# A change to a kernel

A Trainium2 kernel in raw Bass. Each change is traced through the code before it is run; then its result is given, and at the end why.

## The inputs

From the reference program:

~~~python
D_MODEL = 1024
BATCH = 1
SEQ = 256
DEPTH = 2
DEC_BATCH = 8
DEC_SEQ = 4
PAST_LEN = 1024
PAGE_SIZE = 128
HEAD_DIM = 64
N_HEADS = D_MODEL // HEAD_DIM
H_SB = N_HEADS // 2
H_MOBA = N_HEADS - H_SB
MOBA_BLOCK = 256
MOBA_TOPK = 3
NSA_HQ = N_HEADS
NSA_HKV = 4
NSA_GROUP = NSA_HQ // NSA_HKV
CMP_BLOCK = 32
CMP_STRIDE = 16
CMP_HIDDEN = 256
SLC_BLOCK = 64
SLC_TOPK = 16
WINDOW = 512
D_FF = ((8 * D_MODEL + 3 * 256 - 1) // (3 * 256)) * 256
ROPE_THETA = 10000.0
NORM_EPS = 1e-6
SB_QBLOCK = 128
GATHER_QBLOCK = 16
N_EVEN = (DEPTH + 1) // 2
N_ODD = DEPTH // 2
EVEN_IN = 3 * N_HEADS * HEAD_DIM
ODD_IN = NSA_HQ * HEAD_DIM + 6 * NSA_HKV * HEAD_DIM + 3 * NSA_HQ
NEG_BIG = -1e30
FORCE_SCORE = 1e9
kernel_name = 'hybrid_stickbreak_moba_nsa_step'
_drawn_inputs = setup_inputs
def setup_inputs(seed: int = 0) -> dict:
    key = jax.random.key(seed)
    ks = jax.random.split(key, 24)
    n_pages = PAST_LEN // PAGE_SIZE
    n_pool = (5 * DEC_BATCH * n_pages + 3) // 4
    win_eff = min(WINDOW, PAST_LEN)
    f32 = jnp.float32
    def nrm(k, shape, scale=1.0):
        return jax.random.normal(k, shape, f32) * scale
    def gain(k, shape):
        return 1.0 + 0.02 * jax.random.normal(k, shape, f32)
    page_table = jax.random.permutation(ks[0], n_pool)[:DEC_BATCH * n_pages].reshape(DEC_BATCH, n_pages).astype(jnp.int32)
    return {
        'x_prompt': nrm(ks[1], (BATCH, SEQ, D_MODEL)),
        'x_sample': nrm(ks[2], (DEC_BATCH, DEC_SEQ, D_MODEL)),
        'cache_kv0': nrm(ks[3], (N_EVEN, n_pool, PAGE_SIZE, 2, N_HEADS, HEAD_DIM)),
        'cache_kv1': nrm(ks[4], (N_ODD, n_pool, PAGE_SIZE, 4, NSA_HKV, HEAD_DIM)),
        'state_win': nrm(ks[5], (N_ODD, DEC_BATCH, win_eff, 2, NSA_HKV, HEAD_DIM)),
        'page_table': page_table,
        'g_mix0': gain(ks[6], (N_EVEN, D_MODEL)),
        'w_in0': nrm(ks[7], (N_EVEN, D_MODEL, EVEN_IN), D_MODEL ** -0.5),
        'g_q0': gain(ks[8], (N_EVEN, HEAD_DIM)),
        'g_k0': gain(ks[9], (N_EVEN, HEAD_DIM)),
        'w_out0': nrm(ks[10], (N_EVEN, N_HEADS * HEAD_DIM, D_MODEL), (N_HEADS * HEAD_DIM) ** -0.5),
        'g_mix1': gain(ks[11], (N_ODD, D_MODEL)),
        'w_in1': nrm(ks[12], (N_ODD, D_MODEL, ODD_IN), D_MODEL ** -0.5),
        'g_q1': gain(ks[13], (N_ODD, HEAD_DIM)),
        'g_k1': gain(ks[14], (N_ODD, 3, HEAD_DIM)),
        'cmp_pe': nrm(ks[15], (N_ODD, 2, CMP_BLOCK, HEAD_DIM), 0.1),
        'cmp_w1': nrm(ks[16], (N_ODD, 2, CMP_BLOCK * HEAD_DIM, CMP_HIDDEN), (CMP_BLOCK * HEAD_DIM) ** -0.5),
        'cmp_w2': nrm(ks[17], (N_ODD, 2, CMP_HIDDEN, HEAD_DIM), CMP_HIDDEN ** -0.5),
        'w_out1': nrm(ks[18], (N_ODD, NSA_HQ * HEAD_DIM, D_MODEL), (NSA_HQ * HEAD_DIM) ** -0.5),
        'g_ffn': gain(ks[19], (DEPTH, D_MODEL)),
        'w_gu': nrm(ks[20], (DEPTH, D_MODEL, 2 * D_FF), D_MODEL ** -0.5),
        'w_down': nrm(ks[21], (DEPTH, D_FF, D_MODEL), D_FF ** -0.5),
    }
def setup_inputs(seed=0):
    import zlib
    import numpy as np
    out = dict(_drawn_inputs(seed))
    spreads = {}
    factors = {'g_mix0': 2.722,
     'g_q0': 8.0,
     'g_k0': 5.224,
     'g_mix1': 2.819,
     'g_q1': 8.0,
     'g_k1': 4.141,
     'g_ffn': 2.985,
     'cmp_pe': 4.449}
    for name, (base, spread) in spreads.items():
        noise = np.random.default_rng([zlib.crc32(name.encode()), seed]).standard_normal(out[name].shape)
        drawn = base * np.exp(spread * noise) if base else spread * noise
        out[name] = __import__('jax').numpy.asarray(drawn.astype(out[name].dtype))
    for name, factor in factors.items():
        out[name] = (out[name] * factor).astype(out[name].dtype)
    return out
~~~

## The kernel

This version passes the check below. Parts that the changes do not touch are left out, as marked.

~~~python
from contextlib import ExitStack
import concourse.bass as bass
from concourse import mybir
import numpy as np
F32 = mybir.dt.float32
I32 = mybir.dt.int32
ALU = mybir.AluOpType
ACT = mybir.ActivationFunctionType
AX = mybir.AxisListType.X
P = 128
D = 1024
KD = D // P
TP, NB, NQ = 256, 8, 4
TS = NB * NQ
T = TP + TS
PAST, PAGE = 1024, 128
NPG = PAST // PAGE
HD, NH, NKV = 64, 16, 4
DFF = 2816
FT = DFF // P
N0 = 3 * NH * HD
# ... lines 22 to 29 left out
EPS = 1e-6
SC = HD ** -0.5
NEG = -1e30
WT = (P, P, TS)
# ... lines 34 to 45 stand in the diff
    c = {}
    c["ident"] = np.eye(P)
    c["mean"] = np.full((P, P), 1.0 / D)
    r = np.arange(P)
# ... lines 50 to 87 left out
def trunk(nc, off, x_prompt, x_sample, cache_kv0, cache_kv1, state_win, page_table, w_in0, w_out0, w_in1, w_out1,
# ... lines 89 to 91 left out
    with ctx:
        def sb(name, cols, dt=F32, rows=P):
            return ctx.enter_context(nc.sbuf_tensor(name, [rows, cols], dt))
        def sem(name):
            return ctx.enter_context(nc.semaphore(name))
        hT = sb("hT", KD * T)[:].rearrange("p (k t) -> p k t", t=T)
        xT = sb("xT", KD * T)[:].rearrange("p (k t) -> p k t", t=T)
        oT = xT
        ring = sb("ring", SLOTS * SLOTW)[:].rearrange("p (s n) -> p s n", s=SLOTS)
        proj_t = sb("proj", 3 * N0)
# ... lines 102 to 106 left out
        qT = sb("qT", KD * T)[:].rearrange("p (k t) -> p k t", t=T)
        kT = sb("kT", KD * T)[:].rearrange("p (k t) -> p k t", t=T)
        x2T, sqT = qT, kT
        big = sb("big", 2 * 8 * 512)
        KT = big[:].rearrange("p (b i n) -> p b i n", b=2, i=8)
        actT = big[:, 0:FT * T].rearrange("p (f t) -> p f t", t=T)
        KC = big[:].rearrange("p (b i o n) -> p b i o n", b=2, i=8, o=8)
        XTp = big[:, 0:8 * P].rearrange("p (i o n) -> p i o n", i=8, o=8)
        PTp = big[:, 2048:4096].rearrange("p (b n) -> p b n", b=2)
        R = sb("rows", 4 * RW)[:].rearrange("p (r n) -> p r n", r=4)
        pq = sb("pq", 2944)
        qb0 = pq[:, 0:2048].rearrange("p (b i c) -> p b i c", b=NB, i=8)
        PT0 = pq[:, 0:2304].rearrange("p (y c n) -> p y c n", y=2, c=9)
        qb1 = pq[:, 0:1024].rearrange("p (b i c) -> p b i c", b=NB, i=2)
# ... lines 121 to 128 stand in the diff
        vc = sb("vc", NB * KVW)[:].rearrange("p (b n) -> p b n", b=NB)
        kcp = sb("kcp", NKV * NCP)[:].rearrange("p (h n) -> p h n", h=NKV)
        vcp = sb("vcp", KVW)
        w2 = sb("w2", 4 * HD)[:].rearrange("p (k h n) -> p k h n", k=2, h=2)
        ct = sb("ct", sum(n for _, n in off.values()))
        gc = sb("gc", 4 * KD)
# ... lines 135 to 138 left out
        rst = R[:, 3, 0:T]
        smp_t = sb("smp", 2 * P)
        smp = smp_t[:].rearrange("p (b n) -> p b n", b=2)
        pages = sb("pages", NB * NPG, I32, 1)
# ... lines 143 to 148 left out
        ps = [ctx.enter_context(nc.psum_tensor(f"ps{i}", [P, 512], F32)) for i in range(8)]
# ... lines 150 to 154 left out
        def rep(ap, axis, n):
            a = ap.unsqueeze(axis)
            shape = list(a.shape)
            shape[axis] = n
            return a.broadcast_to(shape)
        s_page, s_x, s_first, s_const, s_kv, s_out, s_w1 = (sem(n) for n in ("s_page", "s_x", "s_first", "s_const", "s_kv", "s_out", "s_w1"))
        s_slot = [sem(f"s_slot{i}") for i in range(SLOTS)]
        s_half = [sem(f"s_half{i}") for i in range(SLOTS)]
        x_t, x_e, y_t, y_e = sem("x_turned"), sem("x_kept"), sem("y_turned"), sem("y_kept")
        n_sq = [sem(f"squares{i}") for i in range(4)]
        n_ac = [sem(f"squares_summed{i}") for i in range(4)]
        n_ps = [sem(f"meansq{i}") for i in range(4)]
        n_rc = [sem(f"recip{i}") for i in range(4)]
        n_rs = [sem(f"rstd{i}") for i in range(4)]
        n_x = [sem(f"normed{i}") for i in range(4)]
        L2 = range(2)
        in_p, in_e, in_q = ([sem(f"{n}{i}") for i in L2] for n in ("in_done", "in_kept", "in_sample_kept"))
        q_rc, q_rs, q_d = [sem(f"qk_recip{i}") for i in L2], [sem(f"qk_rstd{i}") for i in L2], [sem(f"roped{i}") for i in L2]
        t_p, t_e = [sem(f"qk_turned{i}") for i in L2], [sem(f"qk_kept{i}") for i in L2]
        a_s, a_g, a_m = [sem(f"pscores{i}") for i in L2], sem("psigmoids"), [sem(f"pmax{i}") for i in L2]
        a_e, a_w, a_t = [sem(f"pexp{i}") for i in L2], [sem(f"pweights{i}") for i in L2], [sem(f"pturned{i}") for i in L2]
        a_te, a_pv, a_oe = [sem(f"pkept{i}") for i in L2], [sem(f"pvdone{i}") for i in L2], [sem(f"pokept{i}") for i in L2]
        qb_z, qb_d = [sem(f"qb_zero{i}") for i in L2], [sem(f"qb_ready{i}") for i in L2]
        k_p, k_a, k_d = ([sem(f"{n}{i}") for i in range(3)] for n in ("k_turned", "k_kept_act", "k_kept_dve"))
        k_s, k_n = [sem(f"dscores{i}") for i in L2], [sem(f"dnew{i}") for i in L2]
        r_sg, r_ps = sem("dsigmoids"), [sem(f"scores_read{i}") for i in L2]
        r_m, r_e = [sem(f"dmax{i}") for i in L2], [sem(f"dexp{i}") for i in L2]
        r_w, r_t, r_te = [sem(f"dweights{i}") for i in L2], [sem(f"dturned{i}") for i in L2], [sem(f"dkept{i}") for i in L2]
        v_c, v_x = [sem(f"pv_chunk{i}") for i in L2], [sem(f"heads_picked{i}") for i in L2]
        v_t, v_e = [sem(f"o_turned{i}") for i in L2], [sem(f"o_kept{i}") for i in L2]
        i_m, i_e, i_w, i_p = sem("cmp_max"), sem("cmp_exp"), sem("cmp_probs"), sem("importance")
        i_r = sem("importance_read")
        c_b, c_be, c_h, c_he, c_w, c_we = (sem(n) for n in ("cmp_bias", "cmp_bias_kept", "cmp_hidden", "cmp_silu", "cmp_out", "cmp_kept"))
# ... lines 188 to 197 stand in the diff
        ROPED = ([(1, 512, 8, 0), (3, 1536, 8, 1)],
                 [(0, 0, 8, 2), (1, 512, 8, 2), (2, NQ1, 4, 3), (3, NQ1 + 2 * KVW, 4, 4), (4, NQ1 + 4 * KVW, 4, 5)])
        def full_chunks(l, pos):
            return sum(nin[l][n] == 512 for n in IN_ORDER[l][:pos + 1])
# ... lines 202 to 205 left out
        for i, n in enumerate(IN_ORDER[0]):
# ... lines 207 to 252 left out
        for kind, b in order:
            plan.append(((kind, b),) + ((k_p[2], 6 * (b + 1)) if kind == "k1" else (v_c[1], 2 * (b // 2) + 2)))
        ffn_plan(1)
        place, landed, fill = {}, {}, [0] * SLOTS
        landed_half, fill_half = {}, [0] * SLOTS
        ringed = [e for e in plan if e[2]]
        def n_dmas(name):
            return {"k0": 4, "v0": 4, "gu": 2, "cmp": NPG, "k1": NPG // 2 + 1, "v1": NPG // 2 + 1}.get(name[0], 1)
        for i, e in enumerate(ringed):
            s = i % SLOTS
            fill[s] += 16 * n_dmas(e[0])
            place[e[0]], landed[e[0]] = s, fill[s]
            if e[0][0] in ("k1", "v1"):
                fill_half[s] += 16 * (NPG // 2)
                landed_half[e[0]] = fill_half[s]
        def take(eng, *name):
            s = place[name]
            eng.wait_ge(s_slot[s], landed[name])
# ... lines 271 to 281 stand in the diff
        def page(eng, b, pg):
            return bass.ds(eng.value_load(pages[0:1, b * NPG + pg:b * NPG + pg + 1], min_val=0,
                                          max_val=cache_kv0.shape[1] - 1), 1)
        def page_jobs1(slot, kind, b):
            c = cache_kv1[0].rearrange("g s kv h d -> g s kv (h d)")
            return [(slot[:, r * KVW:(r + 1) * KVW], (c, b, r, 2 + (kind == "v1"))) for r in range(NPG)]
        def kept_k1(eng, b, i):
            if b % 2 == 0 and i % 2 == 1:
                eng.wait_ge(k_d[2], 3 * (b // 2) + i // 2 + 1)
            else:
                eng.wait_ge(k_a[2], 9 * (b // 2) + (3 + i + 1 if b % 2 else i // 2 + 1))
        block = ctx.enter_context(nc.Block())
        @block.sync
        def _(sp):
            n_first = off["group"][0]
            sp.dma_start(ct[:, 0:n_first], consts[:, 0:n_first]).then_inc(s_first, 16)
            for t in range(2):
                sp.dma_start(proj[:, t, 0:D], x_prompt[0, t * P:(t + 1) * P, :]).then_inc(s_x, 16)
            sp.dma_start(proj[0:TS, 2, 0:D], x_sample.rearrange("b q d -> (b q) d")).then_inc(s_x, 16)
            sp.dma_start(gc[:], gcol).then_inc(s_first, 16)
            sp.dma_start(pages[:], page_table.rearrange("b n -> (b n)").unsqueeze(0)).then_inc(s_page, 16)
            def late_constants():
                sp.dma_start(ct[:, n_first:], consts[:, n_first:]).then_inc(s_const, 16)
                sp.dma_start(gr[:], grow).then_inc(s_const, 16)
                sp.dma_start(pec[:], pecol).then_inc(s_const, 16)
                sp.dma_start(w2[:, :, :, :], cmp_w2[0].rearrange("k (h p) n -> p k h n", p=P)).then_inc(s_const, 16)
            sp.wait_ge(s_page, 16)
# ... lines 309 to 329 stand in the diff
                if kind == "w1r":
                    if name[1] == 0:
                        sp.wait_ge(t_p[0], 12)
                        sp.wait_ge(s_kv, 48)
                        for t in range(3):
                            sp.dma_start(proj[:, t, 0:8 * CH].rearrange("p (i n) -> p i n", n=CH),
                                         w1_h[:, t // 2, 8 * (t % 2):8 * (t % 2) + 8, :]).then_inc(s_w1, 16)
                    else:
                        sp.wait_ge(a_pv[0], NH)
                        for t in range(2):
                            sp.dma_start(proj[:, t, 8 * CH:12 * CH].rearrange("p (i n) -> p i n", n=CH),
                                         w1_h[:, 1, 8 + 4 * t:12 + 4 * t, :]).then_inc(s_w1, 16)
                    continue
                if i >= SLOTS:
# ... lines 344 to 350 stand in the diff
                if kind == "in":
                    l, n = name[1:]
                    w = nin[l][n]
                    jobs = [(slot[:, 0:8 * w].rearrange("p (k n) -> p k n", k=8), w_in[l][:, :, n * 512:n * 512 + w])]
                elif kind == "out":
                    l, n = name[1:]
                    jobs = [(slot.rearrange("p (k n) -> p k n", k=8), w_out[l][:, :, n * 512:(n + 1) * 512])]
                elif kind == "gu":
                    l, n = name[1:]
                    w = w_gu[l].rearrange("(k p) n -> p k n", p=P)
                    d = slot.rearrange("p (k n) -> p k n", k=8)
                    jobs = [(d[:, :, j * 256:(j + 1) * 256], w[:, :, j * DFF + n * 256:j * DFF + (n + 1) * 256])
                            for j in range(2)]
                elif kind == "down":
# ... lines 365 to 388 left out
                for dst, src in jobs:
                    if isinstance(src, tuple):
                        c, b, pg, part = src
                        src = c[page(sp, b, pg), :, part, :].rearrange("g s n -> (g s) n")
                    sp.dma_start(dst, src).then_inc(s_slot[s], 16)
        @block.tensor
        def _(pe):
            mm = nc.tensor.matmul
# ... lines 397 to 413 left out
            def mean_cols(i):
                pe.wait_ge(n_ac[i], 1)
                mm(ps[7][:, 0:T], C("mean"), sqT[:, 0, :], start=True, stop=True).then_inc(n_ps[i], 1)
            def project_in(l):
                for i, n in enumerate(IN_ORDER[l]):
                    w = nin[l][n]
                    src = take(pe, "in", l, n)[:, 0:8 * w].rearrange("p (k n) -> p k n", k=8)
# ... lines 421 to 423 left out
                    for t in range(2):
                        for k in range(KD):
                            if i == 0 and t == 0:
                                pe.wait_ge(n_x[2 * l], k + 1)
# ... lines 428 to 440 left out
            def turn_qk(l, lo, hi):
# ... lines 442 to 454 left out
                if hi < 11 or l == 0:
                    pe.wait_ge(t_e[l], hi)
            def prompt0():
                def scores(j):
# ... lines 459 to 466 left out
                    for e in range(2):
                        mm(ps[e][:, P:3 * P], q[e][:, P:2 * P], k[e][:, 0:2 * P], start=True, stop=True).then_inc(a_s[0], 1)
# ... lines 469 to 495 left out
            def decode_k0():
                pe.wait_ge(qb_d[0], 1)
                for cc in range(17):
                    if cc < 16:
                        src = take(pe, "k0", cc)
# ... lines 501 to 550 left out
            def values0(bp, quarter):
                if quarter == 0 and bp >= 1:
                    pe.wait_ge(v_x[0], bp)
                src = take(pe, "v0", bp, quarter)
                for r in range(2):
                    c = quarter * 2 + r
                    for b2 in range(2):
                        q = 32 * (2 * (bp % 2) + b2)
                        for y in range(2):
                            lo = b2 * 64 + y * 32
                            a = (b2 * 2 + r) * D + y * 512
                            last = mm(ps[5][lo:lo + 32, :], PT0[:, y, c, q:q + 32], src[:, a:a + 512], start=c == 0, stop=False)
                if quarter == 3:
                    for b2 in range(2):
                        q = 32 * (2 * (bp % 2) + b2)
                        for y in range(2):
                            lo = b2 * 64 + y * 32
                            last = mm(ps[5][lo:lo + 32, :], PT0[0:TS, y, 8, q:q + 32],
                                      proj[0:TS, 2, 2 * D + y * 512:2 * D + (y + 1) * 512], start=False, stop=True)
                last.then_inc(v_c[0], 1)
            def project_out(l):
                for n in range(2):
                    src = take(pe, "out", l, n).rearrange("p (k n) -> p k n", k=8)
                    for j in range(4):
                        i = n * 4 + j
                        if i >= 4:
                            pe.wait_ge(o_e[l], i - 3)
                        for k in range(KD):
# ... lines 579 to 628 stand in the diff
                pe.wait_ge(c_he, 4 * b + 2)
                if b >= 1:
                    pe.wait_ge(c_we, 2 * b)
                for par in range(2):
                    for kp in range(2):
                        for hf in range(2):
                            h = 2 * kp + par
                            last = mm(ps[6][par * 64:par * 64 + 64, kp * NCS:(kp + 1) * NCS], w2[:, 0, hf, :],
                                      hid[:, hf, h * NCS:(h + 1) * NCS], start=hf == 0, stop=hf == 1)
                last.then_inc(c_w, 1)
            def second_v(b):
                pe.wait_ge(c_he, 4 * b + 4)
                pe.wait_ge(c_we, 2 * b + 1)
                for h in range(NKV):
                    for hf in range(2):
                        last = mm(ps[6][0:NCS, P + h * HD:P + (h + 1) * HD], hid[:, hf, h * NCS:(h + 1) * NCS], w2[:, 1, hf, :],
# ... lines 645 to 689 left out
            def compress_prompt():
                for k in range(2):
# ... lines 692 to 694 left out
                    src = take(pe, "w1", k).rearrange("p (i n) -> p i n", i=16)
# ... lines 696 to 768 left out
            def compressed_and_new(g):
                if g >= 1:
                    pe.wait_ge(r_ps[1], g)
                for b2 in range(2):
                    b, lo = 2 * g + b2, 64 * b2
# ... lines 774 to 796 left out
            def importance(g):
# ... lines 798 to 800 left out
                mm(ps[4][:, 0:64], C("group"), R[:, 2, (g % 2) * 256:(g % 2) * 256 + 64], start=True, stop=True).then_inc(i_p, 1)
            def turn_weights1(g):
# ... lines 803 to 805 left out
                for i in range(4):
# ... lines 807 to 809 left out
                    if i < 3:
                        for c in range(4):
                            j = 4 * i + c
                            src = R[:, 0, j * P:(j + 1) * P] if j < 8 else R[:, 1, (j - 8) * P:(j - 7) * P]
# ... lines 814 to 820 left out
            def values1(g):
# ... lines 822 to 824 left out
                src = [take(pe, "v1", 2 * g + b2) for b2 in range(2)]
# ... lines 826 to 854 left out
            pe.wait_ge(c_we, 2 * NB)
# ... lines 856 to 869 left out
            for b in range(2):
                src = take(pe, "k1", b)
# ... lines 872 to 874 left out
            for g in range(4):
                if g < 3:
                    src = take(pe, "k1", 2 * g + 2)
# ... lines 878 to 885 left out
                if g < 3:
                    compressed_and_new(g + 1)
                    src = take(pe, "k1", 2 * g + 3)
# ... lines 889 to 900 left out
            pe.wait_ge(d_e[1], KD)
# ... lines 902 to 907 left out
        def _(act):
# ... lines 909 to 920 left out
            def project_in(l):
# ... lines 922 to 932 left out
                for i, n in enumerate(IN_ORDER[l]):
                    w = nin[l][n]
                    b = (i % 2) * 3
                    for t in range(2):
                        act.wait_ge(in_p[l], 3 * i + t + 1)
                        f(proj[:, t, n * 512:n * 512 + w], ps[b + t][:, 0:w], ACT.Copy, scale=rt[:, t:t + 1]).then_inc(in_e[l], 1)
                    act.wait_ge(in_p[l], 3 * i + 3)
                    if w == 512:
# ... lines 941 to 943 left out
                        f(smp[:, full % 2, :], ps[b + 2][:, 0:P], ACT.Copy, scale=rt[:, 2:3]).then_inc(in_e[l], 1)
                    else:
                        f(proj[0:TS, 2, n * 512:n * 512 + w], ps[b + 2][0:TS, 0:w], ACT.Copy, scale=rt[0:TS, 2:3]).then_inc(in_e[l], 1)
# ... lines 947 to 983 left out
            def prompt0():
                def probs(h):
                    b = h % 2
                    act.wait_ge(a_s[0], h + 1)
                    if h < 8:
# ... lines 989 to 991 left out
                        f(R[:, 1, b * 384:b * 384 + 384], ps[b][:, 0:384], ACT.Sigmoid, scale=-SC).then_inc(a_g, 1)
                    else:
                        act.wait_ge(a_m[0], h - 7)
                        for t, (lo, hi) in enumerate(((0, 128), (128, 384))):
                            last = f(R[:, 1, b * 384 + lo:b * 384 + hi], R[:, 0, b * 384 + lo:b * 384 + hi], ACT.Exp,
                                     scale=SC, bias=st[:, 8 * b + 2 + t:8 * b + 3 + t], accum_out=st[:, 8 * b + 4 + t:8 * b + 5 + t])
# ... lines 998 to 1049 left out
                    if i % 3 < 2:
                        last = copy(PT0[:, y, c0:c0 + 4, :], v)
                    else:
                        last = copy(PT0[0:TS, y, 8, :], v[0:TS, 0, :])
                    last.then_inc(r_te[0], 1)
# ... lines 1055 to 1071 stand in the diff
                    act.wait_ge(k_p[1], 8 * bb + 2 * i + 1)
                    if bb >= 2:
                        act.wait_ge(c_h, 4 * (bb - 1))
                    x = ps[2][:, :].rearrange("p (n o r) -> p o n r", o=8, r=2)
# ... lines 1076 to 1079 left out
                if bb >= 1 and i % 2 == 1:
# ... lines 1081 to 1085 left out
                    f(hid[:, j % 2, :], ps[j % 2][:, 0:NKV * NCS], ACT.Silu, bias=cb[:, j:j + 1]).then_inc(c_he, 1)
# ... lines 1087 to 1163 left out
            for j in range(4):
# ... lines 1165 to 1167 left out
                f(hidp[:, j, :], ps[PCMP_BANKS[j]][:, 0:NKV * NCP], ACT.Silu, bias=cb[:, j:j + 1]).then_inc(p_he, 1)
# ... lines 1169 to 1185 left out
            for t in range(3):
                for j in range(2):
                    act.wait_ge(y_t, 2 * t + j + 1)
                    if t == 0 and j == 0:
                        act.wait_ge(s_kv, 48 + 16 * 5 + 16 * NB)
                    copy(proj[0:WT[t], t, j * 512:(j + 1) * 512], ps[2 * t + j][0:WT[t], :]).then_inc(y_e, 1)
        @block.vector
        def _(dve):
            v = nc.vector
            chained = [0]
            def link(ins):
                chained[0] += 1
                ins.then_inc(ch, 1)
                dve.wait_ge(ch, chained[0])
            tt, ts = v.tensor_tensor, v.tensor_scalar
            def sum_squares(i):
                for k in range(0, KD, 2):
                    dve.wait_ge(n_sq[i], k + 2)
                    last = tt(sqT[:, k, :], sqT[:, k, :], sqT[:, k + 1, :], ALU.add)
                link(last)
                tt(sqT[:, 0, :], sqT[:, 0, :], sqT[:, 2, :], ALU.add)
                link(tt(sqT[:, 4, :], sqT[:, 4, :], sqT[:, 6, :], ALU.add))
                tt(sqT[:, 0, :], sqT[:, 0, :], sqT[:, 4, :], ALU.add).then_inc(n_ac[i], 1)
            def norm_rows(i):
                sum_squares(i)
                dve.wait_ge(n_ps[i], 1)
# ... lines 1212 to 1218 stand in the diff
                dve.wait_ge(n_rs[i], 1)
            def norm_rope(l):
                A, B = R[:, 0, 0:512], R[:, 1, 0:512]
                h0 = 0
                for gi, (n, c, H, g) in enumerate(ROPED[l]):
# ... lines 1224 to 1232 left out
                    for x in two:
                        last = ts(x, x, 1.0 / HD, EPS, ALU.mult, ALU.add)
# ... lines 1235 to 1239 left out
                    for t in range(3):
# ... lines 1241 to 1250 left out
                        tt(X, a, b, ALU.add).then_inc(q_d[l], 1)
# ... lines 1252 to 1310 left out
            def rows0(g):
# ... lines 1312 to 1324 left out
                tt(S[:, PAST:PAST + TS], ps[4][:, 32:64], C("newneg0", g * TS, (g + 1) * TS), ALU.add).then_inc(r_ps[0], 1)
# ... lines 1326 to 1338 left out
            def pick(l, i):
# ... lines 1340 to 1343 left out
                A = R[:, 2, 512:512 + H * HD]
                link(tt(A.rearrange("p (h d) -> p h d", h=H), ps[5][:, 0:H * HD].rearrange("p (h d) -> p h d", h=H),
                        rep(C(f"head{l}"), 2, HD), ALU.mult))
                v.reduce_sum(osm[:, i % 2, :], A.rearrange("p (h d) -> p d h", h=H), AX).then_inc(v_x[l], 1)
            def project_out(l):
                for i in range(KD):
# ... lines 1350 to 1388 stand in the diff
                    h0a, h0b = hT[:, 2 * cg, 0:HT], hT[:, 2 * cg, HT:T]
                    h1, h1a, h1b = hT[:, 2 * cg + 1, :], hT[:, 2 * cg + 1, 0:HT], hT[:, 2 * cg + 1, HT:T]
                    h1 = h1.rearrange("p (t n) -> p t n", t=2)
                    dve.wait_ge(d_p[l], 7 * cg + 3)
                    v.tensor_copy(u2, m[1])
                    link(tt(h0a, h0a, m[1], ALU.add))
                    tt(h0a, h0a, m[2], ALU.add)
                    dve.wait_ge(d_p[l], 7 * cg + 6)
                    link(tt(u2, u2, m[6], ALU.add))
                    tt(u4, u2, m[5], ALU.add)
                    tt(u3, u2, m[7], ALU.add)
                    link(tt(h1b, h1b, m[5], ALU.add))
                    tt(h0b, h0b, u4, ALU.add)
                    link(tt(h1, h1, rep(u3, 1, 2), ALU.add))
                    if last == 3:
                        dve.wait_ge(d_p[l], 7 * cg + 7)
                        tt(h0b, h0b, m[3], ALU.add).then_inc(d_e[l], 1)
                    else:
# ... lines 1407 to 1424 stand in the diff
                        sum_weights(cg + 1)
                    add_down(cg)
            def compress(n):
                bb, i = n // 8, n % 8
# ... lines 1429 to 1431 left out
                if bb < NB and i < 4:
# ... lines 1433 to 1522 left out
            def rows1(g):
# ... lines 1524 to 1534 left out
                tt(W[:, WIN:WIN + TS], ps[3][:, 96:128], new, ALU.add).then_inc(r_ps[1], 1)
# ... lines 1536 to 1546 left out
            for k in range(KD):
                ts(xT[:, k, :], hT[:, k, :], gc[:, k:k + 1], None, ALU.mult).then_inc(n_x[0], 1)
# ... lines 1549 to 1583 left out
        def _(pool):
            flat_state = state_win[0].rearrange("b w two h d -> b w (two h d)")
            flat_win = win_sample[0].rearrange("b w two h d -> b w (two h d)")
            pool.memset(pq[:], 0.0).then_inc(qb_z[0], 1)
            def spread(l):
                for i, n in enumerate(IN_ORDER[l]):
# ... lines 1590 to 1595 left out
                        last.then_inc(in_q[l], 1)
            def scale_by_gain(i, dst, ready):
                for k in range(KD):
                    pool.wait_ge(ready, k + 1)
# ... lines 1600 to 1612 stand in the diff
            pool.wait_ge(in_q[0], full_chunks(0, 5))
            kv = kv0_prompt[0, 0].rearrange("(t p) two h d -> t p (two h d)", p=P)
            for t in range(2):
                pool.dma_start(kv[t], proj[:, t, D:N0]).then_inc(s_kv, 16)
            pool.dma_start(kv0_sample[0].rearrange("b q two h d -> (b q) (two h d)"), proj[0:TS, 2, D:N0]).then_inc(s_kv, 16)
            pool.wait_ge(t_e[0], 12)
            pool.wait_ge(qb_z[0], 1)
            for p in range(8):
                for e in range(2):
                    h = 2 * (p % 4) + e
                    last = nc.gpsimd.tensor_copy(qb0[e * 64:e * 64 + 64, :, p, h * NQ:(h + 1) * NQ],
                                                 qT[e * 64:e * 64 + 64, p, TP:T].rearrange("p (b q) -> p b q", q=NQ))
            last.then_inc(qb_d[0], 1)
            for b in range(NB):
# ... lines 1627 to 1630 left out
            for i in range(16):
                for k in range(2):
# ... lines 1633 to 1640 left out
                    nc.gpsimd.tensor_tensor(acc, acc, smp_t[:, 0:CH], ALU.add).then_inc(c_a if (i, k) == (15, 1) else pch, 1)
# ... lines 1642 to 1645 left out
            nc.gpsimd.memset(pq[:, 0:1024], 0.0).then_inc(qb_z[1], 1)
# ... lines 1647 to 1650 left out
            for t in range(2):
                rows = slice(t * P, (t + 1) * P)
                pool.dma_start(kv1_prompt[0, 0, rows].rearrange("p k h d -> p (k h d)"), proj[:, t, NQ1:NQ1 + 4 * KVW]).then_inc(s_kv, 16)
                pool.dma_start(win_prompt[0, 0, rows].rearrange("p k h d -> p (k h d)"), proj[:, t, NQ1 + 4 * KVW:NQ1 + 6 * KVW]).then_inc(s_kv, 16)
            pool.dma_start(kv1_sample[0].rearrange("b q k h d -> (b q) (k h d)"), proj[0:TS, 2, NQ1:NQ1 + 4 * KVW]).then_inc(s_kv, 16)
            for b in range(NB):
                pool.dma_start(flat_win[b, WIN - NQ:WIN, :], proj[b * NQ:(b + 1) * NQ, 2, NQ1 + 4 * KVW:NQ1 + 6 * KVW]).then_inc(s_kv, 16)
# ... lines 1658 to 1661 left out
            pool.wait_ge(g_d, 16 * NB)
# ... lines 1663 to 1674 left out
            for i, (name, _, _) in enumerate(ringed):
# ... lines 1676 to 1679 left out
                for dst, (c, b, pg, part) in page_jobs1(ring[:, i % SLOTS, :], *name)[NPG // 2:]:
                    pool.dma_start(dst, c[page(pool, b, pg), :, part, :].rearrange("g s n -> (g s) n")).then_inc(s_half[i % SLOTS], 16)
# ... lines 1682 to 1689 left out
            pool.wait_ge(s_out, 16 * (NB + 3))
            pool.wait_ge(s_kv, 48 + 16 * 5 + 16 * NB)
# ... lines 1692 to 1714 left out
~~~

## The check

Each version is built for the chip and then run in the instruction-level simulator with its race detector on. The run must end, and the outputs must be finite and agree with the reference within bounds. A version can fail by a data race, a semaphore race, a deadlock, NaN or inf, wrong values, a read of memory that it has not written, or a refusal by the build. The simulator fills memory that was never written with NaN and refuses most reads of bytes that still belong to an earlier tile.

## Change 1, to the kernel above

~~~diff
--- before.py
+++ after.py
@@ -34,12 +34,12 @@
 SLOTS = 3
 SLOTW = 4096
 PCMP_BANKS = (0, 1, 6, 7)
-GU_FIRST, GU_BODY = 2, SLOTS
-SP_ITS = (FT // 2 - SLOTS) // SLOTS
-GU_ITS = (FT // 2 - GU_FIRST) // GU_BODY
 RW = 1060
 GATE_ORDER = (1, 2, 0)
-DOWN_ORDER = ((1, 5, 2, 3, 7, 6, 4), (1, 2, 4, 5, 6, 7, 3), (1, 2, 4, 5, 6, 7, 3), (1, 2, 5, 6, 7, 3, 4))
+GU_STEPS = FT // 2
+GU_ORDER = (1, 2, 3, 5, 6, 7, 4)
+GU_SUMS = {5: 0, 6: 1, 7: 2, 3: 3}
+DOWN_ORDER = ((1, 5, 2, 6, 7, 3, 4), (1, 2, 4, 5, 6, 7, 3), (1, 2, 4, 5, 6, 7, 3), (1, 2, 5, 6, 7, 3, 4))
 DOWN_SUMS = {5: 0, 6: 1, 7: 2, 3: 3}
 HK, HT = FT // 2, T // 2
 def constants():
@@ -121,8 +121,11 @@
         PT1 = pq[:, 1024:2944].rearrange("p (j n) -> p j n", j=15)
         pew = pq[:, 2304:2304 + 2 * CH]
         hid = pq[:, 2304:2304 + 2 * 252].rearrange("p (j n) -> p j n", j=2)
-        dsum = proj_t[:, 0:4 * HK * P].rearrange("p (i k n) -> p i k n", i=4, k=HK)
-        tsum = [big[:, FT * T:FT * T + HK * HT], proj_t[:, 5632:5632 + HK * HT], pq[:, 0:HK * HT], proj_t[:, 7216:7216 + HK * HT]]
+        gsum = [proj_t[:, b * 4096:(b + 1) * 4096].rearrange("p (i k y n) -> p i k y n", i=4, k=4, y=2) for b in range(2)]
+        gtsum = kT.rearrange("p k t -> p (k t)").rearrange("p (i k n) -> p i k n", i=4, k=4)
+        dsum = [proj_t[:, a:a + HK * P].rearrange("p (k n) -> p k n", k=HK) for a in (4096, 4096 + HK * P, 0, HK * P)]
+        tsum = [big[:, FT * T:FT * T + HK * HT], qT.rearrange("p k t -> p (k t)")[:, 0:HK * HT], pq[:, 0:HK * HT],
+                proj_t[:, 3 * N0 - HK * HT:3 * N0]]
         tsum = [x.rearrange("p (k n) -> p k n", k=HK) for x in tsum]
         hidp = pq[:, 2304:2304 + 4 * 60].rearrange("p (j n) -> p j n", j=4)
         kc = sb("kc", NB * 2 * NCS)[:].rearrange("p (b i n) -> p b i n", b=NB, i=2)
@@ -188,10 +191,12 @@
         p_h, p_he, p_w, p_we = (sem(n) for n in ("pcmp_hidden", "pcmp_silu", "pcmp_out", "pcmp_kept"))
         g_s, g_d, g_l, g_p = sem("gates_done"), sem("gates_stored"), sem("gates_rows"), sem("gates_prompt")
         o_p, o_e = [sem(f"out_done{i}") for i in L2], [sem(f"out_added{i}") for i in L2]
-        u_p, u_g, u_u, u_a, u_e = ([sem(f"{n}{i}") for i in L2] for n in ("gu_done", "g_scaled", "u_scaled", "silu_done", "act_kept"))
+        u_p, u_g, u_u, u_a, u_e = ([sem(f"{n}{i}") for i in L2] for n in ("gu_done", "g_summed", "u_summed", "silu_done", "act_kept"))
+        u_x, u_w = sem("ffn_x_summed"), sem("gu_weights_summed")
+        NUX, NUW, NDW, NDX = 6, 4 * (GU_STEPS - 1), 16, 7
         c_a = sem("pe_times_w1")
         d_p, d_e = [sem(f"down_done{i}") for i in L2], [sem(f"down_added{i}") for i in L2]
-        d_w, d_x = [sem(f"down_weights_summed{i}") for i in L2], [sem(f"act_summed{i}") for i in L2]
+        d_w, d_x = sem("down_weights_summed"), sem("act_summed")
         ch, pch = sem("vector_chain"), sem("pool_chain")
         nin = [[min(512, n - c) for c in range(0, n, 512)] for n in (N0, N1)]
         IN_ORDER = ([1, 3, 0, 2, 4, 5], [0, 1, 2, 3, 5, 4])
@@ -271,11 +276,18 @@
             if name in landed_half:
                 eng.wait_ge(s_half[s], landed_half[name])
             return ring[:, s, :]
+        def gu_weights(eng, l, n):
+            s = take(eng, "gu", l, n).rearrange("p (h k y j c) -> p h k y j c", h=2, k=4, y=2, j=2)
+            q = {(j, kh): s[:, kh, :, :, j, :] for j in range(2) for kh in range(2)}
+            b = gsum[n % 2]
+            return {1: q[0, 0], 2: q[0, 1], 4: q[1, 1], 0: q[1, 0], 5: b[:, 0], 6: b[:, 1], 7: b[:, 2], 3: b[:, 3]}
+        def gu_out(y):
+            return {x: ps[3 * y + n // 3][:, (n % 3) * HT:(n % 3 + 1) * HT] for n, x in enumerate(GU_ORDER)}
         def down_weights(eng, l, cg):
             s = [take(eng, "down", l, 2 * cg + kh)[:, 0:HK * 256].rearrange("p (k n) -> p k n", k=HK) for kh in range(2)]
             q = {(j, kh): s[kh][:, :, j * P:(j + 1) * P] for j in range(2) for kh in range(2)}
             return {1: q[0, 0], 2: q[0, 1], 4: q[1, 1], 0: q[1, 0],
-                    5: dsum[:, 0], 6: dsum[:, 1], 7: dsum[:, 2], 3: dsum[:, 3]}
+                    5: dsum[0], 6: dsum[1], 7: dsum[2], 3: dsum[3]}
         def down_out(cg):
             b = ((2, 3, 6), (4, 5, 7))[cg % 2]
             return {x: ps[b[n // 3]][:, (n % 3) * HT:(n % 3 + 1) * HT] for n, x in enumerate(DOWN_ORDER[cg])}
@@ -309,21 +321,6 @@
             i = 0
             for name, _, _ in plan:
                 kind = name[0]
-                if kind == "gu" and SLOTS <= name[2] < SLOTS + SP_ITS * SLOTS:
-                    l, n = name[1:]
-                    if n == SLOTS:
-                        w = w_gu[l].rearrange("(k p) n -> p k n", p=P)
-                        with sp.Fori(0, SP_ITS) as it:
-                            for m in range(SLOTS):
-                                s = (i + m) % SLOTS
-                                sp.wait_ge(u_p[l], 2 * SLOTS * it + 2 * (m + 1))
-                                d = ring[:, s, :].rearrange("p (k n) -> p k n", k=8)
-                                for j in range(2):
-                                    sp.dma_start(d[:, :, j * 256:(j + 1) * 256],
-                                                 w[:, :, bass.ds(SLOTS * 256 * it + (j * DFF + (SLOTS + m) * 256), 256)]
-                                                 ).then_inc(s_slot[s], 16)
-                    i += 1
-                    continue
                 if kind == "late":
                     late_constants()
                     continue
@@ -344,7 +341,7 @@
                     before, freed, value = ringed[i - SLOTS]
                     sp.wait_ge(freed, value)
                     if before[0] == "down":
-                        sp.wait_ge(d_w[before[1]], 4 * (before[2] // 2 + 1))
+                        sp.wait_ge(d_w, NDW * before[1] + 4 * (before[2] // 2 + 1))
                 s = i % SLOTS
                 slot = ring[:, s, :]
                 i += 1
@@ -579,50 +576,55 @@
                             last = mm(ps[4 + j][:, 0:T], src[:, k, j * P:(j + 1) * P], oT[:, k, :], start=k == 0, stop=k == KD - 1)
                         last.then_inc(o_p[l], 1)
             def ffn(l):
-                def gate_up(n, it=0):
-                    slot = place[("gu", l, n)]
-                    pe.wait_ge(s_slot[slot], 32 * it + landed[("gu", l, n)])
-                    src = ring[:, slot, :].rearrange("p (k n) -> p k n", k=8)
-                    for j in range(2):
-                        f = 2 * n + j
-                        if f >= 3:
-                            pe.wait_ge(u_u[l], 2 * GU_BODY * it + f - 2)
-                        for y in range(2):
-                            for k in range(KD):
-                                if f == 0 and y == 0:
-                                    pe.wait_ge(n_x[2 * l + 1], k + 1)
-                                last = mm(ps[2 * (f % 3) + y][:, 0:T], src[:, k, y * 256 + j * P:y * 256 + (j + 1) * P],
-                                          x2T[:, k, :], start=k == 0, stop=k == KD - 1)
+                src = take(pe, "gu", l, 0).rearrange("p (k n) -> p k n", k=8)
+                for j in range(2):
+                    for y in range(2):
+                        for k in range(KD):
+                            if j == 0 and y == 0:
+                                pe.wait_ge(n_x[2 * l + 1], k + 1)
+                            last = mm(ps[3 * j + y][:, 0:T], src[:, k, y * 256 + j * P:y * 256 + (j + 1) * P],
+                                      x2T[:, k, :], start=k == 0, stop=k == KD - 1)
+                    last.then_inc(u_p[l], 1)
+                    if j == 0:
+                        mean_cols(2 * l + 1)
+                rhs = {1: xT[:, 0:4, 0:HT], 2: xT[:, 4:8, 0:HT], 3: xT[:, 4:8, HT:T],
+                       5: gtsum[:, 0], 6: gtsum[:, 1], 7: gtsum[:, 2], 4: gtsum[:, 3]}
+                need_t = {1: 1, 2: 1, 3: 2, 5: 3, 7: 4, 6: 5, 4: 6}
+                for n in range(1, GU_STEPS):
+                    lhs = gu_weights(pe, l, n)
+                    for y in range(2):
+                        out = gu_out(y)
+                        pe.wait_ge((u_g, u_u)[y][l], n if n > 1 else 2)
+                        for x in GU_ORDER:
+                            if y == 0 and x in GU_SUMS:
+                                pe.wait_ge(u_w, NUW * l + 4 * (n - 1) + GU_SUMS[x] + 1)
+                            if n == 1 and y == 0:
+                                pe.wait_ge(u_x, NUX * l + need_t[x])
+                            for k in range(4):
+                                last = mm(out[x], lhs[x][:, k, y, :], rhs[x][:, k, :], start=k == 0, stop=k == 3)
                         last.then_inc(u_p[l], 1)
-                        if f == 0:
-                            mean_cols(2 * l + 1)
-                for n in range(GU_FIRST):
-                    gate_up(n)
-                with pe.Fori(0, GU_ITS) as it:
-                    for n in range(GU_FIRST, GU_FIRST + GU_BODY):
-                        gate_up(n, it)
                 for cg in range(4):
                     down(l, cg)
             def down(l, cg):
                 lhs, out = down_weights(pe, l, cg), down_out(cg)
                 act = [[actT[:, kh * HK:(kh + 1) * HK, t * HT:(t + 1) * HT] for t in range(2)] for kh in range(2)]
                 rhs = {1: act[0][0], 2: act[1][0], 3: act[1][1], 4: tsum[3], 5: tsum[0], 6: tsum[1], 7: tsum[2]}
-                need_t = {5: 1, 7: 6, 6: 6, 4: 7}
+                need_t = {5: 1, 7: 5, 6: 6, 4: 7}
                 if cg == 0:
-                    pe.wait_ge(u_u[l], 20)
-                    pe.wait_ge(u_e[l], HK)
+                    pe.wait_ge(u_g[l], GU_STEPS + 1)
+                    pe.wait_ge(u_e[l], HK // 2 + 1)
                 elif cg == 1:
-                    pe.wait_ge(u_u[l], FT)
+                    pe.wait_ge(u_u[l], GU_STEPS + 1)
                 else:
                     pe.wait_ge(d_e[l], 2 * (cg - 1))
                 for x in DOWN_ORDER[cg]:
                     if x in DOWN_SUMS:
-                        pe.wait_ge(d_w[l], 4 * cg + DOWN_SUMS[x] + 1)
+                        pe.wait_ge(d_w, NDW * l + 4 * cg + DOWN_SUMS[x] + 1)
                     if x in need_t and cg == 0:
-                        pe.wait_ge(d_x[l], need_t[x])
+                        pe.wait_ge(d_x, NDX * l + need_t[x])
                     for k in range(HK):
-                        if cg == 0 and x == 2 and k in (0, HK - 1):
-                            pe.wait_ge(u_e[l], FT - 1 if k == 0 else FT)
+                        if cg == 0 and x == 2 and k in (0, HK - 2):
+                            pe.wait_ge(u_e[l], GU_STEPS - 1 if k == 0 else GU_STEPS)
                         last = mm(out[x], lhs[x][:, k, :], rhs[x][:, k, :], start=k == 0, stop=k == HK - 1)
                     last.then_inc(d_p[l], 1)
             def second_k(b):
@@ -1055,17 +1057,11 @@
             def ffn(l):
                 act.wait_ge(n_rc[2 * l + 1], 1)
                 f(rst, R[:, 3, T:2 * T], ACT.Sqrt).then_inc(n_rs[2 * l + 1], 1)
-                def silu(j, it=0):
-                    a = (j % 2) * T
-                    act.wait_ge(u_g[l], 2 * it + j + 1)
-                    if j >= 2:
-                        act.wait_ge(u_e[l], 2 * it + j - 1)
-                    f(R[:, 1, a:a + T], R[:, 0, a:a + T], ACT.Silu).then_inc(u_a[l], 1)
-                silu(0)
-                silu(1)
-                with act.Fori(0, FT // 2 - 1) as it:
-                    silu(2, it)
-                    silu(3, it)
+                for n in range(GU_STEPS):
+                    act.wait_ge(u_g[l], 2 if n == 0 else n + 2)
+                    if n:
+                        act.wait_ge(u_e[l], n)
+                    f(R[:, 1, 0:2 * T], R[:, 0, 0:2 * T], ACT.Silu).then_inc(u_a[l], 1)
             def compress(n):
                 bb, i = n // 8, n % 8
                 if bb < NB and i < 4:
@@ -1212,7 +1208,6 @@
                 link(ts(rt[:, :], ps[7][:, 0:3], EPS, None, ALU.add))
                 v.reciprocal(rt[:, :], rt[:, :]).then_inc(n_rc[i], 1)
             def norm_cols(i):
-                sum_squares(i)
                 dve.wait_ge(n_ps[i], 1)
                 link(ts(R[:, 3, T:2 * T], ps[7][:, 0:T], EPS, None, ALU.add))
                 v.reciprocal(R[:, 3, T:2 * T], R[:, 3, T:2 * T]).then_inc(n_rc[i], 1)
@@ -1350,39 +1345,78 @@
                     dve.wait_ge(o_p[l], i + 1)
                     tt(hT[:, i, :], hT[:, i, :], ps[4 + i % 4][:, 0:T], ALU.add).then_inc(o_e[l], 1)
             def ffn(l):
+                def sum_gu(n):
+                    w = gu_weights(dve, l, n)
+                    if n >= 3:
+                        dve.wait_ge(u_p[l], 2 * (n - 1))
+                    ops = ((5, w[0], w[4], ALU.add), (6, w[5], w[1], ALU.subtract), (7, w[1], w[0], ALU.subtract),
+                           (3, w[2], w[6], ALU.subtract))
+                    for m, (x, a, b, op) in enumerate(ops):
+                        if x in (6, 3):
+                            dve.wait_ge(u_w, NUW * l + 4 * (n - 1) + (1 if x == 6 else 2))
+                        tt(w[x], a, b, op).then_inc(u_w, 1)
+                def scale(j):
+                    dve.wait_ge(u_p[l], j + 1)
+                    tt(R[:, 0, j * T:(j + 1) * T], ps[3 * j][:, 0:T], rst, ALU.mult).then_inc(u_g[l], 1)
+                    tt(R[:, 2, j * T:(j + 1) * T], ps[3 * j + 1][:, 0:T], rst, ALU.mult).then_inc(u_u[l], 1)
+                def norm_x():
+                    r = R[:, 3, 0:T]
+                    for t in range(2):
+                        x = xT[:, :, t * HT:(t + 1) * HT]
+                        tt(x, x2T[:, :, t * HT:(t + 1) * HT], rep(r[:, t * HT:(t + 1) * HT], 1, KD), ALU.mult).then_inc(u_x, 1)
+                    dve.wait_ge(u_x, NUX * l + 2)
+                    b = [[xT[:, 4 * kh:4 * kh + 4, t * HT:(t + 1) * HT] for t in range(2)] for kh in range(2)]
+                    t = [gtsum[:, i] for i in range(4)]
+                    tt(t[0], b[0][1], b[0][0], ALU.subtract).then_inc(u_x, 1)
+                    tt(t[2], b[1][1], b[0][1], ALU.subtract).then_inc(u_x, 1)
+                    dve.wait_ge(u_x, NUX * l + 3)
+                    tt(t[1], b[1][1], t[0], ALU.subtract).then_inc(u_x, 1)
+                    dve.wait_ge(u_x, NUX * l + 5)
+                    tt(t[3], b[1][0], t[1], ALU.subtract).then_inc(u_x, 1)
+                def add_gu(n, y):
+                    m = gu_out(y)
+                    c = R[:, 2 * y, 0:2 * T].rearrange("p (j t n) -> p j t n", j=2, t=2)
+                    u2, u3, u4 = (R[:, r, 576:576 + HT] for r in range(3))
+                    dve.wait_ge(u_p[l], 2 * n + y + 1)
+                    if y == 0:
+                        dve.wait_ge(u_a[l], n)
+                    else:
+                        dve.wait_ge(u_e[l], n)
+                    link(v.tensor_copy(u2, m[1]))
+                    tt(c[:, 0, 0, :], u2, m[2], ALU.add)
+                    link(tt(u2, u2, m[6], ALU.add))
+                    tt(u4, u2, m[5], ALU.add)
+                    link(tt(u3, u2, m[7], ALU.add))
+                    tt(c[:, 0, 1, :], u4, m[3], ALU.add)
+                    tt(c[:, 1, 1, :], u3, m[5], ALU.add)
+                    tt(c[:, 1, 0, :], u3, m[4], ALU.add).then_inc((u_g, u_u)[y][l], 1)
+                sum_squares(2 * l + 1)
+                if l == 1:
+                    dve.wait_ge(s_kv, 48 + 16 * 5 + 16 * NB)
+                sum_gu(1)
                 norm_cols(2 * l + 1)
-                def scale(j, it=0):
-                    a, more = (j % 2) * T, 2 * GU_BODY * it
-                    dve.wait_ge(u_p[l], more + j + 1)
-                    if j >= 2:
-                        dve.wait_ge(u_a[l], more + j - 1)
-                        dve.wait_ge(u_e[l], more + j - 1)
-                    tt(R[:, 0, a:a + T], ps[2 * (j % 3)][:, 0:T], rst, ALU.mult).then_inc(u_g[l], 1)
-                    tt(R[:, 2, a:a + T], ps[2 * (j % 3) + 1][:, 0:T], rst, ALU.mult).then_inc(u_u[l], 1)
-                for j in range(2 * GU_FIRST):
-                    scale(j)
-                with dve.Fori(0, GU_ITS - 1) as it:
-                    for j in range(2 * GU_FIRST, 2 * (GU_FIRST + GU_BODY)):
-                        scale(j, it)
+                scale(0)
+                norm_x()
+                scale(1)
                 act = [[actT[:, kh * HK:(kh + 1) * HK, t * HT:(t + 1) * HT] for t in range(2)] for kh in range(2)]
                 def sum_act(lo, hi):
                     a = [[x[:, lo:hi, :] for x in row] for row in act]
                     t = [x[:, lo:hi, :] for x in tsum]
-                    dve.wait_ge(u_e[l], HK + hi)
-                    tt(t[2], a[1][1], a[0][1], ALU.subtract).then_inc(d_x[l], 1)
-                    tt(t[1], a[1][1], t[0], ALU.subtract).then_inc(d_x[l], 1)
-                    dve.wait_ge(d_x[l], 3 if lo == 0 else 6)
-                    tt(t[3], a[1][0], t[1], ALU.subtract).then_inc(d_x[l], 1)
-                def sum_weights(cg):
+                    dve.wait_ge(u_e[l], (HK + hi) // 2)
+                    tt(t[2], a[1][1], a[0][1], ALU.subtract).then_inc(d_x, 1)
+                    tt(t[1], a[1][1], t[0], ALU.subtract).then_inc(d_x, 1)
+                    dve.wait_ge(d_x, NDX * l + (3 if lo == 0 else 6))
+                    tt(t[3], a[1][0], t[1], ALU.subtract).then_inc(d_x, 1)
+                def sum_weights(cg, lo=0, hi=4):
                     w = down_weights(dve, l, cg)
                     ops = ((5, w[0], w[4], ALU.add), (6, w[5], w[1], ALU.subtract), (7, w[1], w[0], ALU.subtract),
                            (3, w[2], w[6], ALU.subtract))
-                    for n, (x, a, b, op) in enumerate(ops):
+                    for n, (x, a, b, op) in tuple(enumerate(ops))[lo:hi]:
                         if cg >= 1:
                             dve.wait_ge(d_p[l], 7 * (cg - 1) + DOWN_ORDER[cg - 1].index(x) + 1)
                         if x in (6, 3):
-                            dve.wait_ge(d_w[l], 4 * cg + n - (0 if x == 6 else 1))
-                        tt(w[x], a, b, op).then_inc(d_w[l], 1)
+                            dve.wait_ge(d_w, NDW * l + 4 * cg + n - (0 if x == 6 else 1))
+                        tt(w[x], a, b, op).then_inc(d_w, 1)
                 def add_down(cg):
                     m, last = down_out(cg), DOWN_ORDER[cg][-1]
                     u2, u3, u4 = (R[:, r, 576:576 + HT] for r in range(3))
@@ -1407,18 +1441,19 @@
                         tt(h0b, h0b, m[3], ALU.add).then_inc(d_e[l], 1)
                         dve.wait_ge(d_p[l], 7 * cg + 7)
                     tt(h1a, h1a, m[4], ALU.add).then_inc(d_e[l], 1)
-                for j in range(16, FT):
-                    scale(j)
-                    if j == 17:
-                        dve.wait_ge(u_e[l], HK)
-                        if l == 1:
-                            dve.wait_ge(s_kv, 48 + 16 * 5 + 16 * NB)
-                        tt(tsum[0], act[0][1], act[0][0], ALU.subtract).then_inc(d_x[l], 1)
-                        dve.wait_ge(d_x[l], 1)
-                    elif j == 19:
+                for n in range(1, GU_STEPS):
+                    if n + 1 < GU_STEPS:
+                        sum_gu(n + 1)
+                    elif n + 1 == GU_STEPS:
                         sum_act(0, 7)
-                    elif j == 20:
-                        sum_weights(0)
+                        sum_weights(0, 0, 2)
+                    add_gu(n, 0)
+                    add_gu(n, 1)
+                    if n == 6:
+                        dve.wait_ge(u_e[l], HK // 2 + 1)
+                        tt(tsum[0], act[0][1], act[0][0], ALU.subtract).then_inc(d_x, 1)
+                        dve.wait_ge(d_x, NDX * l + 1)
+                sum_weights(0, 2, 4)
                 sum_act(7, HK)
                 for cg in range(4):
                     if cg < 3:
@@ -1600,13 +1635,11 @@
                     nc.gpsimd.tensor_scalar(dst[:, k, :], hT[:, k, :], gc[:, i * KD + k:i * KD + k + 1], None,
                                             ALU.mult).then_inc(n_x[i], 1)
             def gate_up(l):
-                with pool.Fori(0, FT // 2) as it:
-                    for j in range(2):
-                        a = j * T
-                        pool.wait_ge(u_a[l], 2 * it + j + 1)
-                        pool.wait_ge(u_u[l], 2 * it + j + 1)
-                        nc.gpsimd.tensor_tensor(big[:, bass.ds(2 * T * it + a, T)], R[:, 1, a:a + T], R[:, 2, a:a + T],
-                                                ALU.mult).then_inc(u_e[l], 1)
+                for n in range(GU_STEPS):
+                    pool.wait_ge(u_a[l], n + 1)
+                    pool.wait_ge(u_u[l], n + 2)
+                    nc.gpsimd.tensor_tensor(big[:, 2 * T * n:2 * T * (n + 1)], R[:, 1, 0:2 * T], R[:, 2, 0:2 * T],
+                                            ALU.mult).then_inc(u_e[l], 1)
             spread(0)
             pool.wait_ge(q_d[0], 6)
             pool.wait_ge(in_e[0], 3 * len(nin[0]))
~~~

### Trace

1. Hunks in order.
 - Constants: `GU_STEPS` = 11, `GU_ORDER`, `GU_SUMS` added; `DOWN_ORDER[0]` reordered.
 - Buffers: `gsum` in `proj_t`, `gtsum` over `kT`; `dsum` and `tsum` moved.
 - Semaphores: `u_x`, `u_w` added; `d_w`, `d_x` become single semaphores with per-layer offsets.
 - `gu_weights`, `gu_out` added (banks 0-2 for y=0, 3-5 for y=1).
 - sync: the gate/up loop goes, so the general path issues those loads; the `d_w` wait is renumbered.
 - tensor: step 0 plain, steps 1..10 with seven products per y; `down` waits renumbered.
 - scalar: one Silu per step over 2T columns.
 - vector: `sum_gu`, `scale`, `norm_x`, `add_gu`, new loop; `sum_squares` leaves `norm_cols`.
 - gpsimd: one multiply per step.

2. Shapes. T=288, HT=144. The slot is k(8) by y(2) by j(2) by 128 = 4096, as the two load jobs place it at `j * 256`; "h k y j c" with 2·4·2·2·128 = 4096 matches. Each `gsum` is 4·4·2·128 = 4096, so the two end at 8192 of 9216. `gtsum` is 4·4·144 = 2304 = KD·T, which fits `kT`. In PSUM, three products per bank take 432 of 512 columns. Each product runs its four matmuls to the end before the next `start`, so clearing a bank's bits loses no partial sum.

3. Aliases. Does `gtsum` overwrite `sqT` before the mean matmul reads it? `norm_cols` waits `dve.wait_ge(n_ps[i], 1)` before `norm_x`, so that read is over. `xT` is `oT`: `norm_x` follows `scale(0)`, which waits `u_p` 1; that matmul is behind project_out on the tensor queue, and the Trainium skill (TensorE: Matmul & The Clock Gate) has matmuls start and complete in program order. Closed.

4. Counts of `u_x`: two halves (1, 2), then t0=3, t2=4, t1=5, t3=6. `need_t` {5:3, 7:4, 6:5, 4:6} agrees, and NUX=6. `u_w`: four per step for ten steps = 40 = NUW.

5. Counts of `u_p`: step 0 gives 2, then step n, half y leaves 2n+y+1; `add_gu` waits exactly that. `u_g`: `scale(0)` and `scale(1)` leave 2, and `add_gu(n, 0)` leaves n+2. The scalar side waits `2 if n == 0 else n + 2`, which agrees. `u_u` likewise is n+2 after `add_gu(n, 1)`, and gpsimd waits `n + 2`. `down` waits `u_g` 12 = 10+2, which also agrees.

6. PSUM reuse by the tensor engine: `pe.wait_ge((u_g, u_u)[y][l], n if n > 1 else 2)`. Each step n reuses banks 0-2 (y=0) and 3-5 (y=1), read by `add_gu(n-1, y)`.
 - n=1: needs both `scale` reads. u_g=2 covers `ps[0]`, and `ps[1]` precedes it on the vector queue. Waited 2: right.
 - n=2, y=0: needs `add_gu(1, 0)` finished, which is u_g=3. Waited 2, already reached by `scale(1)`.
 - n=5: needs 6, waited 5, which is only `add_gu(3, 0)`.
 - n=10: needs 11, waited 10.
 Half y=1 is short by one in the same way on `u_u`.

7. Does another wait supply the missing order? For n=2, y=0 the first products are x=1 and x=2, into `ps[0]` columns 0:288; neither is in `GU_SUMS`, and the `u_x` waits belong to n=1. The `take` of gu 2 waits only for its load, whose slot is tied to the ring entry three places back, not to `add_gu(1, 0)`. The x=3 wait asks `u_w` = 8, meaning `sum_gu(2)`; the vector loop issues `sum_gu(n + 1)` before `add_gu(n, 0)`, so `sum_gu(2)` precedes `add_gu(1, 0)`. For a middle n, `sum_gu(n)` follows `add_gu(n-2, 1)` but precedes `add_gu(n-1, 0)`: still no order. Between the two uses the tensor engine runs only step n-1's y=1 half, gated by `u_u` ≥ n-1 (2 at n=2).

8. The collision itself: `add_gu(1, 0)` starts after `u_p` 3 and `u_a` 1, then reads `m[1]`, `m[2]`, `m[6]`, `m[5]`, `m[7]`, `m[3]`, `m[4]` from banks 0-2. The tensor engine may then write x=1 of step 2 into `ps[0]` with nothing holding it. The 28 matmuls of y=1 may give the vector engine time to finish, but duration is not order. The Trainium skill's PSUM page says that a TensorE write and a VectorE access of one bank and quadrant at once raise a collision, and asks for semaphore guarding by bank. The suspicion stands.

9. Remaining places. Last gate/up step: `sum_act(0, 7)` writes `tsum[3]` at 7632 and up, over `gsum[1]`, last read by n=9; `add_gu(9, 1)` waited `u_p` 20, so it is free. `sum_weights(0, 0, 2)` writes 4096..6912, also `gsum[1]`. `sum_weights(0, 2, 4)` writes `gsum[0]` after `add_gu(10, 1)` waited 22. Both close.

10. `down` at cg 0: banks 2, 3, 6. Bank 2 is covered by `u_g` 12. Bank 3 first takes x=6, after x=2 waited `u_e` 11, which needs `u_u` 12. Bank 6 has no gate/up user. `d_x` counts 1..7 match `need_t` {5:1, 7:5, 6:6, 4:7}. `u_e` 6 covers f 0..11 for act rows 0..10. These hold.

11. Vector hazards in `add_gu`: u2 is linked before use and before u3; u4 precedes the linked u3. Each op takes at most one PSUM input. gpsimd touches SBUF only. The last users of `proj` before `sum_gu(1)` in layer 0 are partly in lines left out.

12. Ranking: the short wait of step 6 comes first and repeats for n=2..10, both halves, both layers. It is an unordered write over a read in PSUM on every schedule, whatever the timing. Forecast: the race detector should report a tensor write against vector reads in `ps[0]` at step 2, or a similar pair in banks 0-5. If timing alone were judged, the values might survive, which leaves a small chance of passing.

Verdict before the run: it fails with a data race (chance of passing: 5 in 100).

### Result

The version failed with a data race.

~~~text
PsumBankConflict: PSUM bank conflict (core 0): PE WRITE(ps0) and the earlier DVE READ(ps0) both use PSUM bank 0, partitions 0-31, and nothing orders them: the earlier instruction is DVE instruction #487 and engine PE is only synchronized with DVE instructions through #477.
Prior Instruction I-13266 : DVE TensorTensor wait:S[vector_chain]>=105 out=[dt.float32@rows_set+144:[[4240, 128], [1, 144]]] in=[dt.float32@rows_set+2696:[[4240, 128], [1, 144]], dt.float32@ps0_set+288:[[512, 128], [1, 144]]] op=AluOpType.add 
Current Instruction I-7515 :  PE Matmult wait:S[g_summed0]>=2 out=[dt.float32@ps0_set:[[512, 128], [1, 144]]] in=[dt.float32@xT_set:[[2304, 128], [1, 144]], dt.float32@ring_set+8192:[[12288, 128], [1, 128]]] start_tensor_calc=True stop_tensor_calc=False tile_size=(128, 128) tile_position=(0, 0) 
~~~

## Trying a fix

Step 6 found this fault. The matmul into `ps0` waited only for `g_summed0` at 2, while DVE instruction #487, the `m[2]` add reading `ps0` at byte 288, is beyond #477. The same count is short on `u_u`; the wait must be n + 1.

~~~diff
--- before.py
+++ after.py
@@ -595,5 +595,5 @@
                     for y in range(2):
                         out = gu_out(y)
-                        pe.wait_ge((u_g, u_u)[y][l], n if n > 1 else 2)
+                        pe.wait_ge((u_g, u_u)[y][l], n + 1)
                         for x in GU_ORDER:
                             if y == 0 and x in GU_SUMS:
~~~

`add_gu(n - 1, y)` ends by raising its count to n + 1, so the new wait covers every read of the three banks, and n = 1 keeps its 2. No cycle arises: `sum_gu(n)` and `add_gu(n - 1, y)` need only products of earlier steps. The remaining risk is a second fault hidden behind step 2, in the late gate/up steps, in `down`, or in layer 1's reuse of `proj`. Chance of passing: 86 in 100.

The patched version passed the check.

The run confirms the longer wait for both halves and all later steps; the patched version was not run on a chip. It cures the fault and gives up only the unordered overlap.

"the `m[2]` add reading `ps0` at byte 288" is false: offsets count elements, and 288 with `u4` is the `m[3]` add. "need only products of earlier steps" is false: `add_gu` also waits `u_a` or `u_e`, and `sum_gu` a load.

## Why change 1 failed

The rule comes from the kernel's own counts: a step that overwrites banks must be ordered after their last drain. Here no other wait gives that order, so the wait must be for the value which that drain leaves, the prologue's increments included. Before the change, `u_u` at `f - 2` over three bank pairs gave that order. A chip is exposed too (not run): the Trainium skill's PSUM page names the collision, and an early x=1 write could destroy a product not yet read.

The trace in hindsight. Steps 6 and 7 decided it and hold: the first finds the short count, the second rules out any other wait. The message showed only n=2, half y=0; the y=1 shortfall and later n follow from the code. The patched version keeps the aliases, banks and counts of steps 2 to 5 and 9 to 11, and its run raised no objection to them. Step 11's remark on earlier `proj` users rested on left-out lines. No second fault appeared.

To carry over. When a loop reuses PSUM banks that another engine drains, write the semaphore's value after each drain, including the extra increments of a prologue, and compare it with the wait before the reuse at the first, a middle and the last trip. A lower count is a fault unless another wait orders the reuse after that drain.
